# A change to a kernel

A Trainium2 kernel in raw Bass. Each change is traced through the code before it is run; then its result is given, and at the end why.

## The inputs

From the reference program:

~~~python
D_MODEL = 1024
BATCH = 1
SEQ = 256
DEPTH = 1
DEC_BATCH = 8
DEC_SEQ = 1
PAST_LEN = 2048
PAGE_SIZE = 128
D_CONV = D_MODEL // 2
CONV_GROUPS = 4
CONV_WIDTH = 3
D_REC = D_MODEL // 2
N_REC_HEADS = 4
HEAD_K = D_REC // N_REC_HEADS
HEAD_V = D_REC // N_REC_HEADS
D_MIX = D_CONV + D_REC
CHUNK = 64
N_META = 16
N_EXPERTS = 32
TOP_K = 4
D_FF = D_MODEL
SWIGLU_LIMIT = 7.0
SWIGLU_ALPHA = 1.702
EPS = 1e-5
SPLIT_SIZES = (D_CONV, D_CONV, D_CONV, D_REC, D_REC, D_REC, D_REC)
SPLIT_POINTS = tuple(int(p) for p in np.cumsum(SPLIT_SIZES)[:-1])
D_IN = sum(SPLIT_SIZES)
kernel_name = "hymba_conv_hgrn2_moe_step"
_drawn_inputs = setup_inputs
def setup_inputs(seed: int = 0) -> dict:
    key = jax.random.key(seed)
    ks = jax.random.split(key, 20)
    f32 = jnp.float32
    nrm = lambda k, shape, s: jax.random.normal(k, shape, f32) * s
    return {
        "x_prompt": nrm(ks[0], (BATCH, SEQ, D_MODEL), 1.0),
        "x_sample": nrm(ks[1], (DEC_BATCH, DEC_SEQ, D_MODEL), 1.0),
        "state_conv": nrm(ks[2], (DEPTH, DEC_BATCH, CONV_WIDTH - 1, D_CONV), 1.0),
        "state_rec": nrm(ks[3], (DEPTH, DEC_BATCH, N_REC_HEADS, HEAD_K, HEAD_V), 0.5),
        "meta_tokens": nrm(ks[4], (N_META, D_MODEL), 1.0),
        "norm_mix": 1.0 + nrm(ks[5], (DEPTH, D_MODEL), 0.02),
        "w_in": nrm(ks[6], (DEPTH, D_MODEL, D_IN), D_MODEL ** -0.5),
        "conv_w": nrm(ks[7], (DEPTH, CONV_WIDTH, D_CONV), CONV_WIDTH ** -0.5),
        "rec_lower_bound": nrm(ks[8], (DEPTH + 1, D_REC), 0.1),
        "rec_norm": 1.0 + nrm(ks[9], (DEPTH, D_REC), 0.02),
        "w_out": nrm(ks[10], (DEPTH, D_MIX, D_MODEL), D_MIX ** -0.5),
        "norm_ffn": 1.0 + nrm(ks[11], (DEPTH, D_MODEL), 0.02),
        "router_w": nrm(ks[12], (DEPTH, D_MODEL, N_EXPERTS), D_MODEL ** -0.5),
        "router_b": nrm(ks[13], (DEPTH, N_EXPERTS), 0.01),
        "expert_w1": nrm(ks[14], (DEPTH, N_EXPERTS, D_MODEL, 2 * D_FF), D_MODEL ** -0.5),
        "expert_b1": nrm(ks[15], (DEPTH, N_EXPERTS, 2 * D_FF), 0.01),
        "expert_w2": nrm(ks[16], (DEPTH, N_EXPERTS, D_FF, D_MODEL), D_FF ** -0.5),
        "expert_b2": nrm(ks[17], (DEPTH, N_EXPERTS, D_MODEL), 0.01),
        "norm_final": 1.0 + nrm(ks[18], (D_MODEL,), 0.02),
    }
def setup_inputs(seed=0):
    import zlib
    import numpy as np
    out = dict(_drawn_inputs(seed))
    spreads = {}
    factors = {'rec_norm': 2.934,
     'expert_b1': 8.0,
     'expert_b2': 8.0,
     'norm_final': 8.447,
     'router_b': 3.802}
    for name, (base, spread) in spreads.items():
        noise = np.random.default_rng([zlib.crc32(name.encode()), seed]).standard_normal(out[name].shape)
        drawn = base * np.exp(spread * noise) if base else spread * noise
        out[name] = __import__('jax').numpy.asarray(drawn.astype(out[name].dtype))
    for name, factor in factors.items():
        out[name] = (out[name] * factor).astype(out[name].dtype)
    return out
~~~

## The kernel

This version passes the check below. Parts that the changes do not touch are left out, as marked.

~~~python
import concourse.bass as bass
from concourse import mybir
from contextlib import ExitStack
F32 = mybir.dt.float32
BF16 = mybir.dt.bfloat16
U32 = mybir.dt.uint32
I32 = mybir.dt.int32
ALU = mybir.AluOpType
ACT = mybir.ActivationFunctionType
AX = mybir.AxisListType
P = 128
D = 1024
KT = D // P
HALF = D // 2
NS, NM, NP = 8, 16, 256
NM_EARLY = NM - 2
S0C, P0C = NM_EARLY, NS + NM
S1C = S0C + NS
TOK = NS + NM + NP
NT = NP + NS
HEADS = 4
E = 32
TOPK = 4
CAP = 64
# ... lines 25 to 29 left out
LATER_PLACES = [8, 4, 9, 0, 1, 2, 3, 5, 6, 7, 10, 8]
# ... lines 31 to 35 left out
BG, CG, HV, QG, FX, IV, OG = range(7)
ORDER = [2, 0, 1]
TILE_COL = [P0C, P0C + P, 0]
TILE_ROWS = [P, P, NS + NM]
WIDE = [4 * P, 4 * P, P]
def bcast(ap, shape):
    return ap.to_broadcast(shape)
def build_step(nc, x_prompt, x_sample, state_conv, state_rec, meta_tokens, norm_mix, w_in, conv_w,
# ... lines 44 to 47 left out
    with ctx:
        def sem(name):
            return ctx.enter_context(nc.semaphore(name))
        ring = ctx.enter_context(nc.sbuf_tensor("ring", [P, SLOTS, 4096], F32))
# ... lines 52 to 63 left out
        ident = take(P)
# ... lines 65 to 70 left out
        b1_words = take(1024)
# ... lines 72 to 76 left out
        xT, lb2, cT, nconv, qS, kS, router_sb, kk_meta, gains, bounds = lend(
# ... lines 78 to 80 left out
        def cut(ap, n):
            return ap.rearrange("p (a n) -> p a n", n=n)
        def from_(ap, n, at=0):
            return mem[:, ap.offset + at:ap.offset + at + n]
        blocks3 = cut(blocks, P)
        xT3, kk3, vtok3, sog3 = cut(xT, TOK), cut(kk, 512), cut(vtok, 512), cut(sog, 512)
        qC3, kkC3, qS3, kS3, qhat3, srec3 = cut(qC, 512), cut(kkC, 512), cut(qS, 32), cut(kS, 32), cut(qhat, 512), cut(srec, 512)
        bx3, yT3, router3 = cut(bx, TOK), cut(yT, TOK), cut(router_sb, E)
        cT4 = cT.rearrange("p (g b i) -> p g b i", g=4, i=2)
        nconv3 = cut(nconv, 2 + 2 * NS)
        gmix, gconv, grec, gffn = gains[:, 0:8], gains[:, 8:20], gains[:, 20:24], gains[:, 24:32]
        ssq, rstd = small[:, 0:3], small[:, 3:6]
# ... lines 93 to 96 left out
        eps_col = small[:, 36:37]
        meta_row = small[:, 37:38]
        head = small[:, 100:100 + HEADS]
        meta_of = bounds[:, 0:2 * HEADS]
        own = small[:, 92:92 + NS]
# ... lines 102 to 109 left out
        lo = ring[:, 4, :]
        x3 = cut(hi[:, 0:3072], D)
        xn3 = cut(lo[:, 0:3072], D)
        gain_rows = lo[0:40, 3072:3200]
        ones = logf[:, 0:P]
        diag = logf[:, P:P + TOK]
        spread = logf[:, 512:512 + TOK]
        ex3 = cut(hi[:, 0:1024], 512)
        wl3 = cut(hi[:, 1024:2048], 512)
# ... lines 119 to 124 stand in the diff
        logs, sums = kk[:, 0:N_ALL], logf[:, 0:N_ALL]
        sums3 = cut(sums[:, 0:8 * P], 512)
        o_sq3 = cut(yT[:, 1120:2144], 512)
        v_heads = lb2[:, 512:1024]
        def meta_runs(ap):
            return ((ap[..., 0:NM_EARLY], slice(0, S0C)), (ap[..., NM_EARLY:NM], slice(S1C, P0C)))
# ... lines 131 to 136 left out
        hs_parts = [from_(vtok, 512, 512 * g)[0:NS, :] for g in range(3)]
# ... lines 138 to 140 left out
        h3 = cut(from_(kk, 3 * D), D)
        rows3 = cut(from_(vtok, 2 * D), D)
        rest_s = rows3[0:NS, 1]
        hT3 = cut(xT[:, 0:KT * NT], NT)
        H_AT = [NS, P + NS, 0]
        COPIES = 96
        b2_sb = b1_words[COPIES:P, :]
        eq_all = from_(xg, 3 * TOPK * E).rearrange("p (i j e) -> p i j e", i=3, j=TOPK)
        logitT = from_(xg, NT, 3 * TOPK * E)
        junk = from_(xg, HALF // 2, 3 * TOPK * E + NT).bitcast(BF16)
# ... lines 151 to 173 left out
        def part_cols(t):
            at = (t % 2) * HALF + (t // 2) * P
            return slice(at, at + P)
        hnS = from_(vtok, 512, 2 * D).bitcast(BF16)
        combT = from_(vtok, NT, 2 * D)[COPIES:P, :]
# ... lines 179 to 181 left out
        GATED = NP + 32
        ohgT = from_(kk, GATED, few_at)
        acc_q = from_(kk, D // 4, few_at + GATED)
        zeroed = from_(kk, GATED - NT + D // 4, few_at + NT)
        mid_s = from_(kk, 512, few_at).bitcast(BF16)
        oh4 = from_(kk, 2 * P, few_at + 576).rearrange("p (i e s) -> p i e s", i=2, e=2)
        ohS3 = from_(kk, P // 2, few_at + 832).bitcast(BF16).rearrange("p (e s) -> p e s", e=2)
        ohgS3 = from_(kk, P, few_at + 896).rearrange("p (e s) -> p e s", e=2)
        xgT3 = cut(xg, P)
        glu, sig = [from_(yT, D, D * n) for n in range(2)]
        actT3 = cut(sig, P)
        ysb = glu
        fin3 = cut(ring[:, END_PLACE, 0:3 * D], D)
        gfin = ring[:, END_PLACE, 3 * D:4 * D]
        fin_q, gfin_q = fin3[:, 2, 0:D // 4], fin3[:, 2, D // 4:D // 2]
        squares = [ring[:, JUNK_PLACE, HALF * m:HALF * (m + 1)] for m in range(6)]
        ps = ctx.enter_context(nc.psum_tensor("ps", [P, 8, 512], F32))
# ... lines 199 to 209 stand in the diff
        ring_in = [sem(f"ring_in{t}") for t in range(SLOTS)]
        b1_in, b1_step, w_half = sem("b1_in"), sem("b1_step"), sem("w_half")
        half_in = [sem(f"half_in{t}") for t in range(3)]
        step_in = sem("step_in")
# ... lines 214 to 224 stand in the diff
                             "og_ps", "og_tanh", "sog_sb")]
        diff_sb, exp_sb, wl_sb, score_ps, score_sb, decay_exp, khatT_ps, khatT_sb, qhat_sb = [
            sem(n) for n in ("diff_sb", "exp_sb", "wl_sb", "score_ps", "score_sb", "decay_exp",
                             "khatT_ps", "khatT_sb", "qhat_sb")]
        bg_ps, bg_sb, hv_ps, bx_sb, cg_ps, conv_sb, yconv_sb, nconv_step = [
            sem(n) for n in ("bg_ps", "bg_sb", "hv_ps", "bx_sb", "cg_ps", "conv_sb", "yconv_sb", "nconv_step")]
        state_ps, state_sb, o_ps, osq_sb, oss_sb, yrec_sb, yT_ps, yTrec_sb, hs_sb = [
            sem(n) for n in ("state_ps", "state_sb", "o_ps", "osq_sb", "oss_sb", "yrec_sb", "yT_ps",
                             "yTrec_sb", "hs_sb")]
        vdiag_sb, outer_ps, snew_sb, os_ps, os_sb = [
            sem(n) for n in ("vdiag_sb", "outer_ps", "snew_sb", "os_ps", "os_sb")]
        mix_ps, h_sb, h_sq, hrec_sb, hT_ps, hT_act, hT_dve, logitT_ps = [
            sem(n) for n in ("mix_ps", "h_sb", "h_sq", "hrec_sb", "hT_ps", "hT_act", "hT_dve",
                             "logitT_ps")]
        hi_sb, mid_sb, lo_sb, rows_sb, pool_parts = [
            sem(n) for n in ("hi_sb", "mid_sb", "lo_sb", "rows_sb", "pool_parts")]
        logit_ps, gate_step, member_sb, pos_ps, count_step, combT_ps, combT_sb = [
            sem(n) for n in ("logit_ps", "gate_step", "member_sb", "pos_ps",
                             "count_step", "combT_ps", "combT_sb")]
        comb_sb, oh0_sb, xgT0_dve, xgT0_act = [sem(n) for n in ("comb_sb", "oh0_sb", "xgT0_dve", "xgT0_act")]
        pos_moved, oh_sb, ohg_sb, xgT_ps, xgT_sb, ohgT_ps, ohgT_sb, b1_sb = [
            sem(n) for n in ("pos_moved", "oh_sb", "ohg_sb", "xgT_ps", "xgT_sb", "ohgT_ps", "ohgT_sb",
                             "b1_sb")]
        a_ps, w_used, glu_sb, sig_sb, lin_sb, gl_sb, act_sb, actT_ps, actT_sb, y_sb = [
            sem(n) for n in ("a_ps", "w_used", "glu_sb", "sig_sb", "lin_sb", "gl_sb", "act_sb",
                             "actT_ps", "actT_sb", "y_sb")]
        rows_ps, added, fsum_ps, fin_sb = [
            sem(n) for n in ("rows_ps", "added", "fsum_ps", "fin_sb")]
        b_ps, end_ps, end_added, fsq_sb, fbias_sb, frt_sb, stored = [
            sem(n) for n in ("b_ps", "end_ps", "end_added", "fsq_sb", "fbias_sb", "frt_sb", "stored")]
        fmul_sb, fleft_sb = [sem(n) for n in ("fmul_sb", "fleft_sb")]
# ... lines 256 to 261 left out
        F_BANKS = [6, 2, 3, 5]
# ... lines 263 to 281 left out
        w_sb = {g: cut(slots(a), 512) for g, a in {FX: 3, IV: 7, QG: 5, OG: 0, BG: 1, HV: 2, CG: 3}.items()}
# ... lines 283 to 286 left out
        def run_passes(eng, first, later, again=None):
# ... lines 288 to 321 left out
        def landed(eng, c, p, j):
# ... lines 323 to 325 left out
                return place_of(g)
            place = LATER_PLACES[j]
            uses = LATER_PLACES.count(place)
            nth = LATER_PLACES[:j].count(place)
            eng.wait_ge(ring_in[place], (c * PAIRS + p - PAIRS) * (16 * uses) + (FIRST_TOTAL[place] + 16 * nth + 16))
# ... lines 331 to 339 stand in the diff
            sp.dma_start(gain_rows[32:40, :], rec_lower_bound.rearrange("a (h p) -> (a h) p", p=P)).then_inc(gain_in, 16)
            sp.dma_start(w_sb[FX][:, :, 0:256], w_group(FX)[:, :, 0:256]).then_inc(win_in[FX], 16)
            sp.dma_start(w_sb[FX][:, :, 256:512], w_group(FX)[:, :, 256:512]).then_inc(fx_in, 16)
            sp.dma_start(w_sb[QG], w_group(QG)).then_inc(win_in[QG], 16)
            sp.dma_start(w_sb[IV], w_group(IV)).then_inc(win_in[IV], 16)
# ... lines 345 to 351 stand in the diff
            sp.wait_ge(fx_ps, HEADS)
            sp.dma_start(w_sb[CG], w_group(CG)).then_inc(win_in[CG], 16)
            wout_v = w_out[0].rearrange("(t p) n -> p t n", p=P)
            sp.wait_ge(q_ps, HEADS)
            sp.dma_start(wout_sb[0], wout_v[:, 0:4, :]).then_inc(wout_in[0], 16)
# ... lines 357 to 366 left out
            def load_half(g, half, signal):
                p, j = g // LOADS, g % LOADS
                e = 2 * p + j % 2
                to = ring[:, place_of(g), 2048 * half:2048 * half + 2048]
                if j < 8:
                    sp.dma_start(to, w1_v[e, j // 2, :, half]).then_inc(signal, 16)
                else:
                    sp.dma_start(cut(to, D), w2_v[e, (j - 8) // 2, :, 2 * half:2 * half + 2]).then_inc(signal, 16)
# ... lines 375 to 397 left out
            sp.wait_ge(mixc_ps, 3)
# ... lines 399 to 436 left out
            def load_end(c):
                sp.wait_ge(w_used, (c * PAIRS + PAIRS - 1) * LOADS + 2)
                sp.dma_start(gfin, norm_final.unsqueeze(0).to_broadcast([P, D])).then_inc(gfin_in, 16)
                for g in range(4):
                    sp.dma_start(gfin_q[32 * g:32 * g + 32], norm_final[g * D // 4:(g + 1) * D // 4].unsqueeze(0)
                                 .to_broadcast([32, D // 4])).then_inc(gfin_in, 16)
# ... lines 443 to 445 left out
            def store_first():
                for nth, (i, at) in enumerate(((0, slice(0, HALF)), (1, slice(HALF, D)), (0, slice(HALF, D)))):
                    sp.wait_ge(fin_sb, nth + 1)
# ... lines 449 to 475 left out
        def _(pool):
            linked = [0]
            def link(ins):
                linked[0] += 1
                ins.then_inc(pool_link, 1)
                pool.wait_ge(pool_link, linked[0])
# ... lines 482 to 484 left out
            pool.memset(ident, 0.0)
            link(pool.memset(small, 0.0))
            pool.memset(eps_col, EPS)
            link(pool.memset(ones, 1.0))
            pool.dma_start(gffn_q.rearrange("p (u a) -> p u a", a=2),
                           norm_ffn[0].rearrange("(u q a) -> q u a", a=2, q=P)).then_inc(gffn_in, 16)
            keep(ident, ALU.not_equal, 0, 1, [[-1, P]], 1.0).then_inc(ident_sb, 1)
# ... lines 492 to 495 left out
            pool.memset(qS3[:, :, 0:S0C], 0.0)
            pool.memset(kS3[:, :, NS + NM:32], 0.0).then_inc(pool_const, 1)
# ... lines 498 to 502 left out
                halves.append((h, nb, bl_l))
            for h, nb, bl_l in halves:
                keep(bl_l[:, :, 1], ALU.is_ge, 0, 1, [[-2 * h, nb], [0, h]])
                last = pool.memset(bl_l[:, :, 0], 0.0)
            link(last)
# ... lines 508 to 513 stand in the diff
            pool.wait_ge(state_ps, 3)
            pool.wait_ge(outer_ps, 3)
            pool.wait_ge(score_sb, len(SCORES))
            for i in range(2):
                pool.dma_start(h3[:, i], x_prompt[0, i * P:(i + 1) * P, :]).then_inc(xres_in, 16)
            pool.dma_start(h3[0:NS, 2], x_sample[:, 0, :]).then_inc(xres_in, 16)
            pool.wait_ge(nconv_step, 1)
            pool.wait_ge(yconv_sb, 4)
            pool.dma_start(b2_sb, expert_b2[0]).then_inc(b2_in, 16)
# ... lines 523 to 551 left out
            pool.memset(zeroed, 0.0).then_inc(pool_parts, 1)
        @block.scalar
        def _(act):
            act.dma_start(x3[S0C:S1C, 2, :], x_sample[:, 0, :]).then_inc(x_in[2], 16)
            act.dma_start(x3[0:S0C, 2, :], meta_tokens[0:NM_EARLY, :]).then_inc(x_in[2], 16)
            act.dma_start(x3[S1C:P0C, 2, :], meta_tokens[NM_EARLY:NM, :]).then_inc(x_in[2], 16)
# ... lines 558 to 584 stand in the diff
                act.wait_ge(q_ps, h + 1)
                act.activation(qC3.rearrange("p c (h t) -> p c h t", h=HEADS)[:, :, h],
                               ps[:, Q_BANKS[h], P0C:TOK].rearrange("p (c t) -> p c t", c=2), ACT.Copy)
                act.activation(qS3[:, h, S0C:32], ps[:, Q_BANKS[h], S0C:32], ACT.Copy).then_inc(q_sb, 1)
            copy_q(0)
            act.wait_ge(prep_sb, DECAY_DONE)
            act.activation(decay, decay, ACT.Exp).then_inc(decay_exp, 1)
            copy_q(1)
            for c in range(2):
                act.activation(qhat3[:, c], sums3[:, c], ACT.Exp).then_inc(decay_exp, 1)
            def exps(n):
                c, l = STEPS[n]
                act.wait_ge(diff_sb, n + 1)
                for half in range(2):
                    part = ex3[:, n % 2].rearrange("p (m a i) -> p m a i", a=2, i=1 << l)[:, :, half]
                    last = act.activation(part, part, ACT.Exp, scale=(-1.0, 1.0)[half])
# ... lines 601 to 605 left out
            act.activation(b1_parts[64:96, :], b1_raw[64:96, :], ACT.Copy).then_inc(b1_step, 1)
            copy_q(3)
            for what, a in SCHEDULE:
                if what == "rows" and a[0] == IV and (a[2] or a[1] == 2):
                    i = a[1]
                    act.wait_ge(iv_ps, i + 1)
                    act.activation(vtok3[:, i, 0:WIDE[i]], ps[:, 5 + i, 0:WIDE[i]], ACT.Copy).then_inc(v_sb, 1)
                if what == "rows" and a[0] == OG and (a[2] or a[1] == 2):
# ... lines 614 to 617 left out
                    act.activation(sog3[:, i] if i < 2 else sogS, ps[:, 5 + i, 0:WIDE[i]], ACT.Tanh, scale=0.5)\
                        .then_inc(og_tanh, 1)
                if what == "proj" and a[0] == BG:
                    j = a[1]
                    act.wait_ge(bg_ps, j + 1)
                    if j:
                        act.wait_ge(bx_sb, j)
                    act.activation(ctmp[:, S0C:TOK], ps[:, 5, S0C:TOK], ACT.Copy).then_inc(bg_sb, 1)
# ... lines 626 to 632 stand in the diff
                    last.then_inc(vdiag_sb, 1)
                if what == "s0":
                    act.wait_ge(s0_in, 16 * HEADS)
                    act.wait_ge(prep_sb, FS_DONE)
                    for b in range(NS):
                        last = act.activation(s0[:, a, b], s0[:, a, b], ACT.Copy, scale=fS3[:, a, b:b + 1])
                    last.then_inc(s0f_sb, 1)
                if what == "khat":
                    for c in range(2):
                        act.wait_ge(khatT_ps, c + 1)
                        act.activation(kk3[:, c], ps[:, c, :], ACT.Copy).then_inc(khatT_sb, 1)
                    act.wait_ge(khatT_ps, 3)
                    act.activation(kk3[:, 2, 0:P], ps[:, 4, 0:P], ACT.Copy)
                    act.activation(kk_meta[:, 0:P], ps[:, 4, 0:P], ACT.Copy, scale=meta_row).then_inc(khatT_sb, 1)
# ... lines 647 to 652 left out
            act.activation(ex3[:, 0, 0:P], oS, ACT.Square, accum_out=ossq[:, 8:9]).then_inc(osq_sb, 1)
            act.wait_ge(oss_sb, 2)
            act.wait_ge(osq_sb, 3)
            act.activation(orstd, ossq, ACT.Sqrt, bias=eps_col, scale=1.0 / P).then_inc(osq_sb, 1)
            act.wait_ge(mix_ps, 1)
            for g in range(1, 4):
                act.activation(hs_parts[g - 1], ps[32 * g:32 * g + NS, 2, :], ACT.Copy).then_inc(hs_sb, 1)
            def root_of(nth, i, bias):
                r = [P, P, NS][i]
                to = hroot_s if i == 2 else hrstd[:, i:i + 1]
                act.activation(to[0:r], hssq[0:r, i:i + 1], ACT.Sqrt, bias=bias[0:r],
                               scale=1.0 / D).then_inc(root_sb, 1)
            act.wait_ge(h_sb, 1)
            act.activation(rest_s, h3[0:NS, 2], ACT.Square, accum_out=hssq[0:NS, 2:3]).then_inc(h_sq, 1)
# ... lines 667 to 670 left out
            act.activation(in_unit(hnS[0:NS, :]), by_unit(h3[0:NS, 2]), ACT.Copy,
                           scale=hrstd[0:NS, 2:3]).then_inc(hi_sb, 1)
# ... lines 673 to 677 left out
            act.activation(rows3[:, 0], h3[:, 0], ACT.Square, accum_out=hssq[:, 0:1]).then_inc(h_sq, 1)
# ... lines 679 to 681 left out
            act.activation(hT3[:, 0:4, NS:NS + P], ps[:, 0, :].rearrange("p (t b) -> p t b", t=4), ACT.Copy).then_inc(hT_act, 1)
            act.wait_ge(hrec_sb, 2)
            act.activation(in_unit(rows3[:, 0]), by_unit(h3[:, 0]), ACT.Copy, scale=hrstd[:, 0:1]).then_inc(rows_sb, 1)
            act.wait_ge(logitT_ps, 1)
            act.activation(logitT[:, 0:P + NS], ps[:, 2, 0:P + NS], ACT.Copy).then_inc(hT_act, 1)
            act.wait_ge(pool_parts, 2)
            act.activation(mid_s[0:NS, :], rest_s, ACT.Copy).then_inc(mid_sb, 1)
            act.wait_ge(h_sb, 4)
            act.activation(junk, h3[:, 1, 0:HALF], ACT.Square, accum_out=hssq_left).then_inc(h_sq, 1)
# ... lines 691 to 695 left out
            act.activation(junk, h3[:, 1, HALF:D], ACT.Square, accum_out=hssq[:, 1:2]).then_inc(h_sq, 1)
# ... lines 697 to 701 left out
            act.activation(in_unit(rows3[:, 1]), by_unit(h3[:, 1]), ACT.Copy, scale=hrstd[:, 1:2]).then_inc(rows_sb, 1)
            def copy_xgT(n, half):
                act.wait_ge(xgT_ps, n * 2 + half + 1)
                for q in range(4):
                    last = act.activation(xgT3[:, 4 * half + q], ps[:, 4 + half, q * P:(q + 1) * P], ACT.Copy,
                                          scale=gffn_q[:, 4 * half + q:4 * half + q + 1])
                last.then_inc(xgT_sb, 1)
            def pair(c, p, last):
                n = num(c, p)
                def sigmoid(half):
                    act.wait_ge(glu_sb, n * 2 + half + 1)
                    at = slice(half * HALF, (half + 1) * HALF)
                    act.activation(sig[:, at], glu[:, at], ACT.Sigmoid, scale=ALPHA).then_inc(sig_sb, 1)
# ... lines 715 to 720 left out
                act.activation(ohgT[:, 0:NT], ps[:, 4, 0:NT], ACT.Copy).then_inc(ohgT_sb, 1)
# ... lines 722 to 734 left out
                for half in range(2):
# ... lines 736 to 740 left out
                    act.activation(ysb[:, at], psY[:, at], ACT.Copy).then_inc(y_sb, 1)
            def finish(c, first=False):
                def square(n):
# ... lines 744 to 746 left out
                    act.activation(squares[2 * i + half] if i < 2 else squares[4][:, 0:D // 4],
                                   h3[:, i, at] if i < 2 else acc_q, ACT.Square,
                                   accum_out=fssq[:, i, half:half + 1]).then_inc(fsq_sb, 1)
                def root(n, i):
                    act.wait_ge(fsq_sb, c * SUMS + n + 1)
                    act.wait_ge(fbias_sb, c * RECIPS + 2)
                    act.activation(frstd[:, i:i + 1], fssq[:, i, 1:2], ACT.Sqrt, bias=fbias[:, i:i + 1],
                                   scale=1.0 / D).then_inc(frt_sb, 1)
# ... lines 755 to 760 left out
                act.activation(frstd[:, 2:3], ps[:, 7, 0:1], ACT.Sqrt, bias=eps_col, scale=1.0 / D).then_inc(frt_sb, 1)
                if first:
                    act.wait_ge(fmul_sb, 1)
                    act.wait_ge(fbias_sb, 4)
                    act.activation(fin3[:, 1, 0:HALF], fin3[:, 1, 0:HALF], ACT.Copy,
                                   scale=frstd[:, 1:2]).then_inc(fleft_sb, 1)
                    act.wait_ge(fleft_sb, 1)
                    act.dma_start(y_prompt[0, P:2 * P, 0:HALF], fin3[:, 1, 0:HALF]).then_inc(out_done, 16)
            def first_pass(c, ask):
                act.wait_ge(gffn_in, 16)
                act.wait_ge(xgT_ps, 1)
                for t in range(4):
                    moved = act.activation(xgT3[:, t], ps[:, 6, t * P:(t + 1) * P], ACT.Copy,
                                           scale=gffn_q[:, t:t + 1])
# ... lines 775 to 778 left out
                act.activation(gate4, gate4, ACT.Exp).then_inc(gate_step, 1)
                act.wait_ge(combT_ps, 1)
                act.activation(combT, ps[COPIES:P, 5, 0:NT], ACT.Copy).then_inc(combT_sb, 1)
                first_pairs(act, pair, 0, ask)
                finish(c, first=True)
# ... lines 784 to 790 left out
        def _(dve):
            linked = [0]
            def link(ins):
                linked[0] += 1
                ins.then_inc(dve_link, 1)
# ... lines 796 to 828 stand in the diff
                              bcast(bound.unsqueeze(1), [P, 2, HEADS]), ALU.subtract).then_inc(lb_step, 1)
            dve.wait_ge(lb_step, 2)
            link(dve.tensor_tensor(bound_1, bounds[:, 0:4], bounds[:, 4:8], ALU.add))
            link(dve.reciprocal(bound_1, bound_1))
            link(dve.tensor_tensor(bound, bounds[:, 0:4], bound_1, ALU.mult))
# ... lines 834 to 853 stand in the diff
            by_block = [cut(ap[:, 0:8 * P], P) for ap in (decay, sums)]
            dve.tensor_tensor(by_block[0], bcast(by_block[1][:, :, P - 1:P], [P, 8, P]), by_block[1], ALU.subtract)
            dve.tensor_tensor(metas(decay), bcast(metas(sums)[:, :, NM - 1:NM], [P, HEADS, NM]), metas(sums),
                              ALU.subtract).then_inc(prep_sb, 1)
            def diff(n):
# ... lines 859 to 863 left out
                dve.tensor_tensor(at(ex3[:, n % 2]), b, bcast(b[:, :, (1 << l) - 1:1 << l], list(b.shape)), ALU.subtract)\
                    .then_inc(diff_sb, 1)
            def weigh(n):
# ... lines 867 to 869 left out
                for half, side in enumerate((kkC3, qC3)):
# ... lines 871 to 877 left out
            for run, at in meta_runs(metas(decay)):
                last = dve.tensor_tensor(kS3[:, :, at], kS3[:, :, at], run, ALU.mult)
# ... lines 880 to 882 left out
            dve.wait_ge(const_in, 32)
            dve.tensor_tensor(router3, router3, bcast(gffn.unsqueeze(2), [P, KT, E]), ALU.mult).then_inc(prep_sb, 1)
# ... lines 885 to 887 left out
            for what, a in SCHEDULE:
# ... lines 889 to 905 left out
                if what == "proj" and a[0] == HV:
# ... lines 907 to 909 left out
                    dve.tensor_tensor(bx3[:, j, S0C:TOK], ctmp[:, S0C:TOK], ps[:, 6, S0C:TOK], ALU.mult).then_inc(bx_sb, 1)
# ... lines 911 to 919 left out
                    dve.scalar_tensor_tensor(ys, cT4[:, j, :, 0], w[0], ys, ALU.mult, ALU.add).then_inc(conv_sb, 1)
                    if j == 3:
# ... lines 922 to 924 left out
                        dve.tensor_copy(after[:, :, :, 1], bx3[:, :, S0C:S1C]).then_inc(nconv_step, 1)
# ... lines 926 to 953 left out
                if what == "outer":
                    dve.wait_ge(outer_ps, a + 1)
                    for bank, (h, n) in zip(OUTER_BANKS, ROUNDS[a]):
                        dve.wait_ge(s0f_sb, h + 1)
# ... lines 958 to 974 left out
                if what == "recur" and a == 1:
# ... lines 976 to 979 left out
                    dve.tensor_reduce(oS, ssum.rearrange("p (b v) -> p v b", b=NS), AX.X, ALU.add).then_inc(os_sb, 1)
# ... lines 981 to 995 left out
            for c in range(2):
                dve.wait_ge(yT_ps, c + 1)
                at = TILE_COL[c]
                dve.tensor_tensor(yT3[:, 4:8, at:at + P],
                                  ps[:, (3, 0)[c], :].rearrange("p (h t) -> p h t", h=HEADS),
                                  bcast(grec.unsqueeze(2), [P, HEADS, P]), ALU.mult).then_inc(yTrec_sb, 1)
            dve.wait_ge(yT_ps, 3)
            dve.tensor_tensor(yT3[:, 4:8, S0C:S1C], ps[:, 1, 0:P].rearrange("p (h b) -> p h b", b=32)[:, :, S0C:S1C],
                              bcast(grec.unsqueeze(2), [P, HEADS, NS]), ALU.mult).then_inc(yTrec_sb, 1)
            dve.wait_ge(xres_in, 48)
            def recip(nth, i):
                dve.wait_ge(root_sb, 3 + nth)
# ... lines 1008 to 1084 left out
            hot_tiles(slice(0, 1), 0).then_inc(oh0_sb, 1)
# ... lines 1086 to 1102 left out
            hot_tiles(slice(1, 2), 0).then_inc(oh0_sb, 1)
# ... lines 1104 to 1123 left out
            def finish(c, first=False):
# ... lines 1125 to 1140 left out
                dve.wait_ge(gfin_in, c * 80 + 80)
# ... lines 1142 to 1214 left out
            def first_pass(c, ask):
                dve.wait_ge(gffn_in, 16)
# ... lines 1217 to 1230 left out
                link(dve.tensor_tensor(eq_gates, bcast(iota32.unsqueeze(1).unsqueeze(1), shape),
                                       bcast(idxf[:, :, 0:TOPK].unsqueeze(3), shape), ALU.is_equal))
                for i in range(3):
                    r = [P, P, NS][i]
                    link(dve.tensor_tensor(eq_gates[0:r, i], eq_gates[0:r, i],
                                           bcast(gate4[0:r, i].unsqueeze(2), [r, TOPK, E]), ALU.mult))
                    last = dve.tensor_reduce(comb3[0:r, i], eq_gates[0:r, i].rearrange("p j e -> p e j"), AX.X, ALU.add)
# ... lines 1238 to 1242 left out
                pair(c, 0, False, adds=False, first=True)
                first_pairs(dve, pair, 1, ask)
                finish(c, first=True)
# ... lines 1246 to 1251 left out
                pair(c, 0, False, adds=False)
                later_pairs(dve, c, pair, 1)
                finish(c)
            run_passes(dve, first_pass, later_pass)
        @block.tensor
# ... lines 1257 to 1275 stand in the diff
                at = TILE_COL[i]
                for t in range(4 * half, 4 * half + 4):
                    last = mm(ps[:, bank, :], xT3[:, t, at:at + P], w_sb[g][:, t, :],
                              start=(t == 0), stop=(t == KT - 1))
                if half:
                    last.then_inc(done, 1)
            def stacked(g, bank, done):
                for t in range(KT):
                    for h in range(HEADS):
# ... lines 1285 to 1303 stand in the diff
                                    ident[0:2 * NS, 0:2 * NS])
# ... lines 1305 to 1311 stand in the diff
                if what == "rows":
                    g, i, half = a
                    if half == 0:
                        pe.wait_ge(win_in[g], 16)
                        if g == OG:
# ... lines 1317 to 1319 left out
                    done = iv_ps if g == IV else og_ps
                    if i < 2:
                        rows_of(g, i, half, 5 + i, done)
                    else:
                        stacked(g, 7, done)
                if what == "proj":
                    g, j = a
                    bank, done, used = {BG: (5, bg_ps, bg_sb), HV: (6, hv_ps, bx_sb), CG: (7, cg_ps, yconv_sb)}[g]
                    if j:
                        pe.wait_ge(used, j)
                    else:
                        pe.wait_ge(sog_sb, bank - 4)
                    columns_of(g, j, bank, done)
                if what == "khat":
# ... lines 1334 to 1340 left out
                    pe.transpose(ps[:, 4, 0:P], kS, ident).then_inc(khatT_ps, 1)
                if what == "score":
                    kind, n = SCORES[a]
                    if a < 2:
                        pe.wait_ge(fx_exp, HEADS)
                    else:
                        pe.wait_ge(score_sb, a - 1)
                    if kind == "diag":
                        pe.wait_ge(kk_sb, HEADS)
# ... lines 1350 to 1430 left out
            mix(0, True).then_inc(mixc_ps, 1)
            pe.wait_ge(nconv_step, 3)
            mix(1, True).then_inc(mixc_ps, 1)
            pe.wait_ge(os_sb, 1)
            mix_samples(True).then_inc(mixc_ps, 1)
# ... lines 1436 to 1441 left out
            pe.transpose(ps[:, 1, 0:P], oS, ident).then_inc(yT_ps, 1)
# ... lines 1443 to 1454 left out
            def route(at, width, steps, done=None):
# ... lines 1456 to 1459 left out
                if done is not None:
                    last.then_inc(done, 1)
# ... lines 1462 to 1493 left out
            def bias():
# ... lines 1495 to 1604 left out
            def pair(c, p, last, adds=True, first=False):
# ... lines 1606 to 1616 left out
                def turn_gates():
                    pe.wait_ge(ohg_sb, n + 1)
                    for m in range(3):
                        r = [P, P, NS][m]
                        gated = ohgS3[0:NS] if m == 2 else oh4[:, m]
                        done = pe.transpose(ps[:, 4, m * P:m * P + r], gated.rearrange("p e s -> p (e s)"),
# ... lines 1623 to 1627 left out
                for t, banks in order:
# ... lines 1629 to 1642 left out
                    for b in banks:
                        for e in range(2):
                            col = (t % 2) * 2 * D + b * HALF
                            done = mm(ps[CAP * e:CAP * e + CAP, b, :], xgT3[:, t, CAP * e:CAP * e + CAP],
# ... lines 1647 to 1668 left out
                def turn_act(half):
                    pe.wait_ge(act_sb, n * 2 + half + 1)
                    for q in range(4):
                        done = pe.transpose(ps[:, 6 + half, q * P:(q + 1) * P],
# ... lines 1673 to 1677 left out
                for v in range(2):
# ... lines 1679 to 1682 left out
                    for part in range(2 if split else 1):
# ... lines 1684 to 1687 left out
                        steps = range(2 * part, 2 * part + 2) if split else range(4)
# ... lines 1689 to 1691 left out
                        for half, t in order:
# ... lines 1693 to 1696 left out
                            for e in range(2):
                                col = t * D + half * HALF
                                done = mm(ps[CAP * e:CAP * e + CAP, 4 + half, :],
# ... lines 1700 to 1736 left out
~~~

## The check

Each version is built for the chip and then run in the instruction-level simulator with its race detector on. The run must end, and the outputs must be finite and agree with the reference within bounds. A version can fail by a data race, a semaphore race, a deadlock, NaN or inf, wrong values, a read of memory that it has not written, or a refusal by the build. The simulator fills memory that was never written with NaN and refuses most reads of bytes that still belong to an earlier tile.

## Change 1, to the kernel above

~~~diff
--- before.py
+++ after.py
@@ -119,6 +119,7 @@
         sc3 = cut(hi[:, 2048:3072], 512)
         vdiag = hi[:, 3072:4096]
         s0 = lo.rearrange("p (h b v) -> p h b v", h=HEADS, b=NS)
+        xr3 = cut(from_(b1_words, KT * TOK), TOK)
         N_ALL = 8 * P + HEADS * NM
         f3 = cut(yT[:, 0:HEADS * TOK], TOK)
         decay = yT[:, 1120:1120 + N_ALL]
@@ -199,11 +200,15 @@
         psA = ps[:, 0:4, :].rearrange("p a n -> p (a n)")
         psY = ps[:, 4:6, :].rearrange("p a n -> p (a n)")
         FS_DONE, SUMS_DONE, DECAY_DONE, KHAT_DONE, ROUTER_DONE = range(1, 6)
-        XT_DONE, GAINS_DONE, SPREAD_DONE, CROW_DONE = range(1, 5)
+        GMIX_TURNED, FEW_TURNED = 1, 2
+        GAINS_DONE, SPREAD_DONE, CROW_DONE = range(FEW_TURNED + KT + 1, FEW_TURNED + KT + 4)
+        OWN_SB, META_ROW, DIAG_0, X1_SQUARED, FEW_RAW, DIAG_2, RAW_6, DIAG_1, RAW_7, SPREAD_SB, GAINS_SB, CROW_SB = range(1, 13)
+        SQUARED_0, GMIX_SB, SQUARED_2 = 1, 2, 3
+        ACT_RAW = 6
         prep_sb, front_ps = sem("prep_sb"), sem("front_ps")
         x_in = [sem(f"x_in{i}") for i in range(3)]
-        gain_in, crow_in, s0_in, const_in, xres_in, gffn_in, b2_in, gfin_in = [
-            sem(n) for n in ("gain_in", "crow_in", "s0_in", "const_in", "xres_in",
+        gmix_in, gain_in, crow_in, s0_in, const_in, xres_in, gffn_in, b2_in, gfin_in = [
+            sem(n) for n in ("gmix_in", "gain_in", "crow_in", "s0_in", "const_in", "xres_in",
                              "gffn_in", "b2_in", "gfin_in")]
         win_in = [sem(f"win_in{g}") for g in range(7)]
         wout_in = [sem(f"wout_in{g}") for g in range(2)]
@@ -214,11 +219,9 @@
         out_done, state_out, rec_out, conv_out = [
             sem(n) for n in ("out_done", "state_out", "rec_out", "conv_out")]
         pool_const, pool_link, dve_link = [sem(n) for n in ("pool_const", "pool_link", "dve_link")]
-        ident_sb, own_sb, s0f_sb, mixc_ps = [
-            sem(n) for n in ("ident_sb", "own_sb", "s0f_sb", "mixc_ps")]
-        gains_sb, x_sq, root_sb, diag_sb, xT_dve, fx_in = [
-            sem(n) for n in ("gains_sb", "x_sq", "root_sb", "diag_sb", "xT_dve",
-                             "fx_in")]
+        ident_sb, s0f_sb, mixc_ps = [sem(n) for n in ("ident_sb", "s0f_sb", "mixc_ps")]
+        front_sb, front_act, root_sb, xT_pool, fx_in, fx_sb = [
+            sem(n) for n in ("front_sb", "front_act", "root_sb", "xT_pool", "fx_in", "fx_sb")]
         lb_step = sem("lb_step")
         fx_ps, fx_exp, f_sb, logf_sb, kk_sb, iv_ps, v_sb, q_ps, q_sb, og_ps, og_tanh, sog_sb = [
             sem(n) for n in ("fx_ps", "fx_exp", "f_sb", "logf_sb", "kk_sb", "iv_ps", "v_sb", "q_ps", "q_sb",
@@ -331,9 +334,9 @@
             return place
         @block.sync
         def _(sp):
-            for i in range(2):
-                sp.dma_start(x3[:, i, :], x_prompt[0, i * P:(i + 1) * P, :]).then_inc(x_in[i], 16)
-            sp.dma_start(gain_rows[0:8, :], norm_mix[0].rearrange("(t p) -> t p", p=P)).then_inc(gain_in, 16)
+            sp.dma_start(x3[:, 0, :], x_prompt[0, 0:P, :]).then_inc(x_in[0], 16)
+            sp.dma_start(gain_rows[0:8, :], norm_mix[0].rearrange("(t p) -> t p", p=P)).then_inc(gmix_in, 16)
+            sp.dma_start(x3[:, 1, :], x_prompt[0, P:2 * P, :]).then_inc(x_in[1], 16)
             sp.dma_start(gain_rows[8:20, :], conv_w[0].rearrange("j (g p) -> (j g) p", p=P)).then_inc(gain_in, 16)
             sp.dma_start(gain_rows[20:24, :], rec_norm[0].rearrange("(g p) -> g p", p=P)).then_inc(gain_in, 16)
             sp.dma_start(gain_rows[24:32, :], norm_ffn[0].rearrange("(t p) -> t p", p=P)).then_inc(gain_in, 16)
@@ -345,7 +348,8 @@
             sp.dma_start(w_sb[OG], w_group(OG)).then_inc(win_in[OG], 16)
             sp.dma_start(w_sb[BG], w_group(BG)).then_inc(win_in[BG], 16)
             sp.dma_start(w_sb[HV], w_group(HV)).then_inc(win_in[HV], 16)
-            sp.wait_ge(x_sq, 3)
+            sp.wait_ge(front_act, SQUARED_2)
+            sp.wait_ge(front_sb, X1_SQUARED)
             sp.wait_ge(front_ps, GAINS_DONE)
             for h in range(HEADS):
                 sp.dma_start(s0[:, h], state_rec[0, :, h].rearrange("b k v -> k b v")).then_inc(s0_in, 16)
@@ -508,6 +512,12 @@
             for h, nb, bl_l in halves:
                 last = keep(bl_l[:, :, 1], ALU.is_ge, h - 1, -1, [[2 * h, nb], [0, h]])
             last.then_inc(pool_const, 1)
+            pool.wait_ge(front_act, SQUARED_2 + ACT_RAW)
+            pool.wait_ge(front_sb, SPREAD_SB)
+            for u in range(4):
+                steps = slice(2 * u, 2 * u + 2)
+                pool.tensor_tensor(xT3[:, steps], xr3[:, steps], bcast(spread.unsqueeze(1), [P, 2, TOK]), ALU.mult)\
+                    .then_inc(xT_pool, 1)
             pool.wait_ge(fx_ps, 1)
             for part in range(3):
                 pool.dma_start(b1_raw[32 * part:32 * part + 32, :], expert_b1[0]).then_inc(b1_in, 16)
@@ -558,27 +568,45 @@
             act.dma_start(crow, state_conv[0].rearrange("b i n -> (b i) n")).then_inc(crow_in, 16)
             act.wait_ge(ident_sb, 1)
             act.activation(small[:, 110:111], small[:, 111:112], ACT.Sqrt)
-            for i in range(3):
+            def token_root(i):
+                r = TILE_ROWS[i]
+                act.activation(rstd[0:r, i:i + 1], ssq[0:r, i:i + 1], ACT.Sqrt, bias=eps_col[0:r],
+                               scale=1.0 / D).then_inc(root_sb, 1)
+            def token_squares(i):
                 r = TILE_ROWS[i]
                 act.wait_ge(x_in[i], 48 if i == 2 else 16)
                 act.activation(lo[0:r, i * D:(i + 1) * D], x3[0:r, i], ACT.Square, accum_out=ssq[0:r, i:i + 1])\
-                    .then_inc(x_sq, 1)
-                act.wait_ge(x_sq, i + 1)
-                act.activation(rstd[0:r, i:i + 1], ssq[0:r, i:i + 1], ACT.Sqrt, bias=eps_col[0:r],
-                               scale=1.0 / D).then_inc(root_sb, 1)
+                    .then_inc(front_act, 1)
+            token_squares(0)
+            act.wait_ge(front_act, SQUARED_0)
+            token_root(0)
+            act.wait_ge(front_ps, GMIX_TURNED)
+            act.activation(gmix, ps[:, 7, 0:8], ACT.Copy).then_inc(front_act, 1)
+            token_squares(2)
+            act.wait_ge(front_act, SQUARED_2)
+            token_root(2)
+            act.wait_ge(front_act, GMIX_SB)
+            for t in range(ACT_RAW):
+                if t == 3:
+                    act.wait_ge(front_sb, X1_SQUARED)
+                    token_root(1)
+                act.wait_ge(front_ps, FEW_TURNED + t - t % 2 + 2)
+                act.activation(xr3[:, t, P0C:TOK], ps[:, t // 2, (t % 2) * NP:(t % 2 + 1) * NP], ACT.Copy,
+                               scale=gmix[:, t:t + 1]).then_inc(front_act, 1)
             act.dma_start(router3, router_w[0].rearrange("(t p) n -> p t n", p=P)).then_inc(const_in, 16)
             act.dma_start(rb, router_b.to_broadcast([P, E])).then_inc(const_in, 16)
             act.wait_ge(lb_step, 1)
             act.activation(bounds[:, 0:8], bounds[:, 0:8], ACT.Exp).then_inc(lb_step, 1)
             for h in range(HEADS):
-                act.wait_ge(fx_ps, h + 1)
-                act.activation(f3[:, h], ps[:, F_BANKS[h], 0:TOK], ACT.Exp, scale=-1.0).then_inc(fx_exp, 1)
+                act.wait_ge(fx_sb, h + 1)
+                act.activation(f3[:, h], f3[:, h], ACT.Exp, scale=-1.0).then_inc(fx_exp, 1)
             for h in range(HEADS):
                 act.wait_ge(f_sb, h + 1)
                 act.activation(prompt(logs)[:, :, h], f3[:, h, P0C:TOK].rearrange("p (c t) -> p c t", c=2), ACT.Ln)
                 for run, at in meta_runs(metas(logs)[:, h]):
                     last = act.activation(run, f3[:, h, at], ACT.Ln)
                 last.then_inc(logf_sb, 1)
+            act.wait_ge(xT_pool, 4)
             act.wait_ge(b1_in, 48)
             act.activation(b1_parts[0:96, :], b1_raw[0:96, :], ACT.Copy).then_inc(b1_step, 1)
             def copy_q(h):
@@ -626,7 +654,7 @@
                 if what == "b1":
                     act.activation(b1_parts[32:64, :], b1_raw[32:64, :], ACT.Copy).then_inc(b1_step, 1)
                 if what == "vdiag":
-                    act.wait_ge(own_sb, 1)
+                    act.wait_ge(front_sb, OWN_SB)
                     act.wait_ge(v_sb, 3)
                     for b in range(NS):
                         last = act.activation(vdiag[:, b * P:(b + 1) * P], vtok3[:, 2, 0:P], ACT.Copy, scale=own[:, b:b + 1])
@@ -796,33 +824,38 @@
                 dve.wait_ge(dve_link, linked[0])
             dve.wait_ge(ident_sb, 1)
             eye = ident.rearrange("p (h b) -> p b h", b=32)[:, S0C:S1C]
-            dve.tensor_reduce(own, eye, AX.X, ALU.add).then_inc(own_sb, 1)
+            dve.tensor_reduce(own, eye, AX.X, ALU.add).then_inc(front_sb, 1)
             dve.tensor_reduce(head, cut(ident, 32), AX.X, ALU.add)
             dve.tensor_reduce(meta_of[:, 0:HEADS], cut(ident, 32)[:, :, 0:S0C], AX.X, ALU.add)
             link(dve.tensor_reduce(meta_of[:, HEADS:2 * HEADS], cut(ident, 32)[:, :, S1C:P0C], AX.X, ALU.add))
-            dve.tensor_reduce(meta_row, meta_of, AX.X, ALU.add).then_inc(own_sb, 1)
-            def spread_diag(i):
+            dve.tensor_reduce(meta_row, meta_of, AX.X, ALU.add).then_inc(front_sb, 1)
+            def spread_diag(nth, i):
                 r, at = TILE_ROWS[i], TILE_COL[i]
-                dve.wait_ge(root_sb, i + 1)
+                dve.wait_ge(root_sb, nth + 1)
                 link(dve.reciprocal(rstd[0:r, i:i + 1], rstd[0:r, i:i + 1]))
                 dve.tensor_scalar(diag[0:r, at:at + r], ident[0:r, 0:r], rstd[0:r, i:i + 1], None, ALU.mult)\
-                    .then_inc(diag_sb, 1)
-            spread_diag(0)
-            spread_diag(1)
-            spread_diag(2)
-            few = xT3[:, :, 0:P0C]
+                    .then_inc(front_sb, 1)
+            def raw_step(t):
+                dve.wait_ge(front_ps, FEW_TURNED + t - t % 2 + 2)
+                dve.tensor_scalar(xr3[:, t, P0C:TOK], ps[:, t // 2, (t % 2) * NP:(t % 2 + 1) * NP],
+                                  gmix[:, t:t + 1], None, ALU.mult).then_inc(front_sb, 1)
+            spread_diag(0, 0)
+            dve.wait_ge(x_in[1], 16)
+            dve.scalar_tensor_tensor(lo[:, D:2 * D], x3[:, 1], 1.0, x3[:, 1], ALU.mult, ALU.mult,
+                                     accum_out=ssq[:, 1:2]).then_inc(front_sb, 1)
+            dve.wait_ge(front_act, GMIX_SB)
+            dve.wait_ge(front_ps, FEW_TURNED)
+            dve.tensor_tensor(xr3[:, :, 0:P0C], ps[:, 4, 0:KT * P0C].rearrange("p (t b) -> p t b", t=KT),
+                              bcast(gmix.unsqueeze(2), [P, KT, P0C]), ALU.mult).then_inc(front_sb, 1)
+            spread_diag(1, 2)
+            raw_step(6)
+            spread_diag(2, 1)
+            raw_step(7)
+            dve.wait_ge(front_ps, SPREAD_DONE)
+            dve.tensor_copy(spread, ps[:, 5, 0:TOK]).then_inc(front_sb, 1)
             dve.wait_ge(front_ps, GAINS_DONE)
-            dve.tensor_copy(gains, ps[:, 7, 0:40]).then_inc(gains_sb, 1)
-            dve.wait_ge(gains_sb, 1)
-            dve.wait_ge(front_ps, XT_DONE)
-            link(dve.tensor_tensor(few, ps[:, 4, 0:KT * P0C].rearrange("p (t b) -> p t b", t=KT),
-                                   bcast(gmix.unsqueeze(2), [P, KT, P0C]), ALU.mult))
-            dve.wait_ge(front_ps, SPREAD_DONE)
-            link(dve.tensor_copy(spread, ps[:, 5, 0:TOK]))
-            dve.tensor_tensor(few, few, bcast(spread[:, 0:P0C].unsqueeze(1), [P, KT, P0C]), ALU.mult).then_inc(xT_dve, 1)
-            for t in range(KT):
-                dve.scalar_tensor_tensor(xT3[:, t, P0C:TOK], ps[:, t // 2, (t % 2) * NP:(t % 2 + 1) * NP],
-                                         gmix[:, t:t + 1], spread[:, P0C:TOK], ALU.mult, ALU.mult).then_inc(xT_dve, 1)
+            dve.tensor_copy(gains[:, 8:40], ps[:, 7, 16:48]).then_inc(front_sb, 1)
+            dve.wait_ge(front_sb, GAINS_SB)
             raw = gains[:, 32:40].rearrange("p (a h) -> p a h", a=2)
             link(dve.tensor_tensor(bound, raw[:, 0], raw[:, 1], ALU.max))
             dve.tensor_tensor(bounds[:, 0:8].rearrange("p (a h) -> p a h", a=2), raw,
@@ -834,20 +867,29 @@
             dve.tensor_scalar(grec, grec, 0.5, None, ALU.mult)
             link(dve.tensor_scalar(bound_1, bound, -1.0, 1.0, ALU.mult, ALU.add))
             dve.wait_ge(pool_const, 1)
+            def keys(h):
+                f = f3[:, h]
+                dve.wait_ge(f_sb, h + 1)
+                dve.tensor_scalar(kkC3.rearrange("p c (h t) -> p c h t", h=HEADS)[:, :, h],
+                                  f[:, P0C:TOK].rearrange("p (c t) -> p c t", c=2), -1.0, 1.0, ALU.mult, ALU.add)
+                dve.tensor_scalar(kS3[:, h, 0:P0C], f[:, 0:P0C], -1.0, 1.0, ALU.mult, ALU.add).then_inc(kk_sb, 1)
+            dve.wait_ge(front_sb, SPREAD_SB)
             for h in range(HEADS):
                 f = f3[:, h]
+                dve.wait_ge(fx_ps, h + 1)
+                dve.tensor_tensor(f, ps[:, F_BANKS[h], 0:TOK], spread, ALU.mult).then_inc(fx_sb, 1)
+                if h:
+                    keys(h - 1)
                 dve.wait_ge(fx_exp, h + 1)
                 link(dve.tensor_scalar(f, f, 1.0, None, ALU.add))
                 link(dve.reciprocal(f, f))
                 dve.tensor_scalar(f, f, bound_1[:, h:h + 1], bound[:, h:h + 1], ALU.mult, ALU.add).then_inc(f_sb, 1)
-                dve.wait_ge(f_sb, h + 1)
-                dve.tensor_scalar(kkC3.rearrange("p c (h t) -> p c h t", h=HEADS)[:, :, h],
-                                  f[:, P0C:TOK].rearrange("p (c t) -> p c t", c=2), -1.0, 1.0, ALU.mult, ALU.add)
-                dve.tensor_scalar(kS3[:, h, 0:P0C], f[:, 0:P0C], -1.0, 1.0, ALU.mult, ALU.add).then_inc(kk_sb, 1)
+            keys(HEADS - 1)
             dve.wait_ge(front_ps, CROW_DONE)
-            dve.tensor_copy(cT4, ps[:, 7, 64:128].rearrange("p (g b i) -> p g b i", g=4, i=2)).then_inc(gains_sb, 1)
+            dve.tensor_copy(cT4, ps[:, 7, 64:128].rearrange("p (g b i) -> p g b i", g=4, i=2)).then_inc(front_sb, 1)
             dve.wait_ge(kk_sb, HEADS)
             dve.tensor_scalar(fS3, kS3[:, :, S0C:S1C], -1.0, 1.0, ALU.mult, ALU.add).then_inc(prep_sb, 1)
+            dve.wait_ge(xT_pool, 4)
             dve.wait_ge(logf_sb, HEADS)
             dve.tensor_tensor_scan(sums, chain, logs, 0.0, ALU.mult, ALU.add).then_inc(prep_sb, 1)
             dve.wait_ge(prep_sb, SUMS_DONE)
@@ -1257,19 +1299,29 @@
         def _(pe):
             mm = pe.matmul
             pe.wait_ge(ident_sb, 1)
-            for i in range(3):
-                pe.wait_ge(x_in[i], 48 if i == 2 else 16)
-                for t in range(KT):
-                    to = ps[:, 4, t * P0C:(t + 1) * P0C] if i == 2 else \
-                        ps[:, t // 2, (t % 2) * NP + i * P:(t % 2) * NP + i * P + P]
-                    r = TILE_ROWS[i]
-                    last = pe.transpose(to, x3[0:r, i, t * P:(t + 1) * P], ident[0:r, 0:r])
+            def turn_x(i, t):
+                to = ps[:, 4, t * P0C:(t + 1) * P0C] if i == 2 else \
+                    ps[:, t // 2, (t % 2) * NP + i * P:(t % 2) * NP + i * P + P]
+                r = TILE_ROWS[i]
+                return pe.transpose(to, x3[0:r, i, t * P:(t + 1) * P], ident[0:r, 0:r])
+            pe.wait_ge(x_in[0], 16)
+            for t in range(KT):
+                turn_x(0, t)
+            pe.wait_ge(gmix_in, 16)
+            pe.transpose(ps[:, 7, 0:8], gain_rows[0:8], ident[0:8, 0:8]).then_inc(front_ps, 1)
+            pe.wait_ge(x_in[2], 48)
+            for t in range(KT):
+                last = turn_x(2, t)
             last.then_inc(front_ps, 1)
-            pe.wait_ge(gain_in, 80)
-            pe.transpose(ps[:, 7, 0:40], gain_rows, ident[0:40, 0:40]).then_inc(front_ps, 1)
-            for i in range(3):
+            pe.wait_ge(x_in[1], 16)
+            for t in range(KT):
+                turn_x(1, t).then_inc(front_ps, 1)
+            pe.wait_ge(gain_in, 64)
+            pe.wait_ge(front_act, GMIX_SB)
+            pe.transpose(ps[:, 7, 8:48], gain_rows, ident[0:40, 0:40]).then_inc(front_ps, 1)
+            for i, done in ((0, DIAG_0), (2, DIAG_2), (1, DIAG_1)):
                 r, at = TILE_ROWS[i], TILE_COL[i]
-                pe.wait_ge(diag_sb, i + 1)
+                pe.wait_ge(front_sb, done)
                 last = mm(ps[:, 5, at:at + r], ones[0:r, :], diag[0:r, at:at + r], start=True, stop=True)
             last.then_inc(front_ps, 1)
             def rows_of(g, i, half, bank, done):
@@ -1285,19 +1337,30 @@
                         last = mm(ps[32 * h:32 * h + 32, bank, 0:P], xT3[:, t, 0:32],
                                   w_sb[g][:, t, h * P:(h + 1) * P], start=(t == 0), stop=(t == KT - 1))
                 last.then_inc(done, 1)
-            def columns_of(g, j, bank, done, first=False):
+            def columns_of(g, j, bank, done):
                 pe.wait_ge(win_in[g], 16)
-                if g == FX and j == 2:
-                    pe.wait_ge(fx_in, 16)
                 for t in range(KT):
-                    if first:
-                        pe.wait_ge(xT_dve, t + 2)
-                    c0 = 0 if g == FX else S0C
-                    last = mm(ps[:, bank, c0:TOK], w_sb[g][:, t, j * P:(j + 1) * P], xT3[:, t, c0:TOK],
+                    if g == QG and j == 0 and t % 2 == 0:
+                        pe.wait_ge(xT_pool, t // 2 + 1)
+                    last = mm(ps[:, bank, S0C:TOK], w_sb[g][:, t, j * P:(j + 1) * P], xT3[:, t, S0C:TOK],
                               start=(t == 0), stop=(t == KT - 1))
                 last.then_inc(done, 1)
+            pe.wait_ge(front_sb, FEW_RAW)
+            pe.wait_ge(win_in[FX], 16)
             for h in range(HEADS):
-                columns_of(FX, h, F_BANKS[h], fx_ps, first=(h == 0))
+                if h == 2:
+                    pe.wait_ge(fx_in, 16)
+                if h == 3:
+                    pe.wait_ge(front_sb, SPREAD_SB)
+                for t in range(KT):
+                    if h == 0 and t < ACT_RAW:
+                        pe.wait_ge(front_act, SQUARED_2 + t + 1)
+                    if h == 0 and t >= ACT_RAW:
+                        pe.wait_ge(front_sb, (RAW_6, RAW_7)[t - ACT_RAW])
+                    last = mm(ps[:, F_BANKS[h], 0:TOK], w_sb[FX][:, t, h * P:(h + 1) * P], xr3[:, t],
+                              start=(t == 0), stop=(t == KT - 1))
+                last.then_inc(fx_ps, 1)
+            pe.wait_ge(front_sb, GAINS_SB)
             pe.wait_ge(crow_in, 16)
             for g in range(4):
                 last = pe.transpose(ps[:, 7, 64 + 16 * g:80 + 16 * g], crow[:, g * P:(g + 1) * P],
@@ -1305,7 +1368,7 @@
             last.then_inc(front_ps, 1)
             for h in range(HEADS):
                 if h == 3:
-                    pe.wait_ge(gains_sb, 2)
+                    pe.wait_ge(front_sb, CROW_SB)
                 columns_of(QG, h, Q_BANKS[h], q_ps)
             pe.wait_ge(fx_exp, HEADS)
             for what, a in SCHEDULE:
~~~

### Trace

1. The hunks in order.
- `xr3`: a new view of 8 × 280 = 2240 words from `b1_words`.
- Semaphores: new constants for `front_ps`, `front_sb`, `front_act`; new `gmix_in`, `xT_pool`, `fx_sb`.
- Sync queue: `norm_mix` rows signal `gmix_in`; the `s0` loads get new waits.
- Pool: forms `xT3` from `xr3` and `spread` in four pairs.
- Scalar: squares for tiles 0 and 2, the `gmix` copy, six raw copies; the FX exponent now works in place on `f3`; a wait on `xT_pool` before `b1_parts`.
- Vector: squares of tile 1, few columns, raw steps 6 and 7, spread, gains 8:40, FX times spread, `keys` delayed by one head, a wait before the scan.
- Tensor: reordered transposes, gains into bank 7 columns 8:48, FX on `xr3`, QG gated on `xT_pool`.

2. The `front_ps` count. The `gmix` transpose makes 1, the last few transpose 2, and `turn_x(1, t)` makes 3 to 10. Gains make 11, the last diagonal matmul 12, crow 13. The constants are GMIX_TURNED 1, FEW_TURNED 2, then `range(11, 14)`. The raw wait `FEW_TURNED + t - t % 2 + 2` gives 4 for t=0 and 1, 6 for t=3, 8 for t=5 and 10 for t=7: both halves of a bank are written before it is read. The Trainium skill's PSUM page says two engines on one bank and quadrant collide. Bank 0 is released at 4, by which time its last transpose has completed, so this closes.

3. The `front_sb` count, in vector order: own 1, meta_row 2, diag 0 3, tile 1 squares 4, few 5, diag 2 6, raw 6 7, diag 1 8, raw 7 9, spread 10, gains 11, crow 12. It matches `range(1, 13)`, and only the vector engine increments it. `front_act`: squares 0 is 1, `gmix` 2, squares 2 3, raw copies 4 to 9. The pool waits for 9 and PE for 4 + t; both agree.

4. Does `root_sb` still pair with its tile? The scalar engine makes roots in order 0, 2, 1. `spread_diag(0, 0)`, `(1, 2)`, `(2, 1)` wait for 1, 2, 3. Root 1 follows `front_sb` 4, when the vector's `accum_out=ssq[:, 1:2]` has landed. The later `root_sb` base of 3 is unchanged. Operands: `x3[:, 1]` twice, both from partition 0, so no quadrant mismatch.

5. Can the front end lock up? Scalar at t=3 waits for vector 4, which needs only root 1 and `x_in[1]`. Vector few needs `front_act` 2 and `front_ps` 2. Diag 2 needs root 2, which scalar issues before its raw loop. Raw 6 needs `front_ps` 10, and PE reaches 10 with only DMA waits and the `ident_sb` wait. Diag 1 needs root 3, given after raw copy 2. PE gains need `gmix` copied; the diagonals need 3, 6, 8. FX h=0 then needs 4..9 of scalar and 7, 9 of vector. No cycle. `bounds` Exp waits for `lb_step` 1, after gains 11, which needs nothing later on scalar.

6. Gains. Forty rows turned to columns 8:48 put rows 8..39 at 16:48; the vector copies 16:48 into `gains[:, 8:40]`. `gmix` comes from columns 0:8, and the second transpose waits for GMIX_SB, so the bank is not written during the scalar read. `gain_in` now has four DMAs, 64, which is the wait; `gmix_in` was met earlier. Crow's transposes wait for GAINS_SB. The vector reads columns 16:48 only after 11.

7. PSUM reuse by FX, banks 6, 2, 3, 5. Bank 6 is unused before. Head 1's bank 2 held steps 4 and 5, read by scalar; head 0 waited for 8 and 9. Head 2's bank 3 held 6 and 7; head 0 waited for RAW_6 and RAW_7. Head 3's bank 5 held the spread, and `if h == 3` waits for SPREAD_SB. The Q banks are defined on left-out lines; banks 0, 1 and 4 have all been drained by waits PE has already passed, and the h=3 wait for CROW_SB guards bank 7. FX banks are read by the vector before `fx_sb`, which precedes `fx_exp`, and PE waits for `fx_exp` 4 before the schedule.

8. Is the arithmetic the same? The norm scale is per token, so it commutes with the projection over D: raw columns times `gmix`, projected, then times `spread` per column. `f` takes columns 0:280, the same width as `spread`. The exponent reads `f3` with scale -1.0. `xT3` is `xr3` times `spread`. Equal to the old values up to rounding.

9. The `f3` handoff, h=0: vector writes, `fx_sb` 1; scalar writes in place, `fx_exp` 1; vector adds, inverts, scales with links, `f_sb` 1; scalar Ln reads after `f_sb`. `keys(0)` runs in trip 1 after `f_sb` 1; `keys(3)` closes the loop. `kk_sb` reaches 4. Same-engine dependence is waited for, as the skill's vector page demands.

10. `lo` and `s0`. Squares write `lo` 0:3072 at tile offsets, and PE reads the gain rows at 3072:3200. The `s0` DMA waits for `front_act` 3, `front_sb` 4 and gains 11, so every writer and reader of `lo` has completed.

11. `spread` lies in `logf` 512:792, and `sums` overwrites it in the scan. Pool reads are covered by `dve.wait_ge(xT_pool, 4)`; the FX products are the vector's own and complete through `fx_exp`. `ones` and `diag` were consumed before `front_ps` 12.

12. Overwriting `xr3`. `b1_parts` seems to sit in `b1_words`. Scalar writes it after `xT_pool` 4, and after waiting for `fx_sb` 4, which implies `fx_ps` 4: PE's last read of `xr3` is done. But does `b1_raw` or another buffer touch words 1024..2239? `pool.wait_ge(fx_ps, 1)` comes with heads 1..3 still reading `xr3`, and the `b1_raw` DMA follows. The placement of `b1_raw` and of the buffers after `b1_words` is on left-out lines, so no printed line shows an overlap. This stays as the open risk.

13. Pool's new operands are SBUF only, so its ban on PSUM is respected. `xr3` parts written by scalar, few and vector are covered by 9 and 10. PE reads `xT3` at QG j=0 after `xT_pool` 1, 2, 3, 4 for t=0, 2, 4, 6. Later groups follow in PE order.

14. Counts, bank releases and handoffs agree. The riskiest access is the 2240-word `xr3` borrowing; its visible end is closed by `act.wait_ge(xT_pool, 4)` after `fx_sb` 4. A race over the unseen part would be the likeliest failure; the forecast is a pass.

Verdict before the run: it passes the check (chance of passing: 71 in 100).

### Result

The version passed the check.

## Why change 1 passed

A near version failed with a data race:

~~~text
PsumBankConflict: PSUM bank conflict (core 0): PE WRITE(ps) and the earlier Activation READ(ps) both use PSUM bank 7, partitions 0-31, and nothing orders them: the earlier instruction is Activation instruction #8 and engine PE is only synchronized with Activation instructions through #0.
Prior Instruction I-861 : ACT Activation wait:S[front_ps]>=1 out=[dt.float32@ring_set+45000:[[45056, 128], [1, 8]]] in=[dt.float32@ps_set+3584:[[4096, 128], [1, 8]], 0, 1, 0] func=ActivationFunctionType.Copy  update:S[front_act]++1
[cut]
~~~

From that version to this one:

~~~diff
--- before.py
+++ after.py
@@ -591,5 +591,5 @@
                     act.wait_ge(front_sb, X1_SQUARED)
                     token_root(1)
-                act.wait_ge(front_ps, FEW_TURNED + t + 1)
+                act.wait_ge(front_ps, FEW_TURNED + t - t % 2 + 2)
                 act.activation(xr3[:, t, P0C:TOK], ps[:, t // 2, (t % 2) * NP:(t % 2 + 1) * NP], ACT.Copy,
                                scale=gmix[:, t:t + 1]).then_inc(front_act, 1)
@@ -837,5 +837,5 @@
                     .then_inc(front_sb, 1)
             def raw_step(t):
-                dve.wait_ge(front_ps, FEW_TURNED + t + 1)
+                dve.wait_ge(front_ps, FEW_TURNED + t - t % 2 + 2)
                 dve.tensor_scalar(xr3[:, t, P0C:TOK], ps[:, t // 2, (t % 2) * NP:(t % 2 + 1) * NP],
                                   gmix[:, t:t + 1], None, ALU.mult).then_inc(front_sb, 1)
@@ -1318,4 +1318,5 @@
                 turn_x(1, t).then_inc(front_ps, 1)
             pe.wait_ge(gain_in, 64)
+            pe.wait_ge(front_act, GMIX_SB)
             pe.transpose(ps[:, 7, 8:48], gain_rows, ident[0:40, 0:40]).then_inc(front_ps, 1)
             for i, done in ((0, DIAG_0), (2, DIAG_2), (1, DIAG_1)):
@@ -1360,4 +1361,5 @@
                               start=(t == 0), stop=(t == KT - 1))
                 last.then_inc(fx_ps, 1)
+            pe.wait_ge(front_sb, GAINS_SB)
             pe.wait_ge(crow_in, 16)
             for g in range(4):
~~~

The easiest place to break is PSUM bank 7. The change puts an early transpose before the gains transpose: the eight `norm_mix` rows are turned into `ps[:, 7, 0:8]`, and all forty rows follow into `ps[:, 7, 8:48]`. Between them Scalar copies `ps[:, 7, 0:8]` into `gmix`. The columns are disjoint, but the rule goes by bank and 32-partition quadrant. The message states it for bank 7, partitions 0-31, and the Trainium skill's PSUM page says the same, disjoint columns included.

`pe.wait_ge(front_act, GMIX_SB)` before the second transpose keeps it right. GMIX_SB is 2, and Scalar's increments come in order: squares of tile 0, then the `gmix` copy, then squares of tile 2. A value of 2 therefore means the copy has finished.

The near version lacked that line; it also lacked the later raw waits and the GAINS_SB wait before crow, on which the message is silent. Its message names I-861, which waits for `front_ps` at 1, reads eight columns of bank 7 and increments `front_act`: the `gmix` copy. The PE writer is not named. By the printed code it is the `ps[:, 7, 8:48]` transpose, because PE was "only synchronized with Activation instructions through #0", and the later crow transposes come after PE has waited for `front_act` up to 9. The DMA waits on `gmix_in`, `x_in` and `gain_in` order PE after data arrival, not after Scalar's read.

The trace in hindsight. The forecast was right. Step 6 decided the reported fault: "the second transpose waits for GMIX_SB, so the bank is not written during the scalar read", which is the ordering the near version lacked. The recounts agree: `front_ps` runs to 13, `front_sb` to 12, `front_act` to 9, and the raw waits are 4, 4, 6, 6, 8, 8, 10, 10. Step 12 left the place of `b1_raw` and of words 1024 to 2239 of `xr3` open, on left-out lines; step 7 rested on the left-out `Q_BANKS`. The pass shows that the checker found no conflict in either for this layout, and settles nothing about a chip.

To carry over. When one PSUM transpose is split so that another engine reads the first part early, check that the writer of the later part waits for that read by bank and quadrant, even if the columns are disjoint.
